# A change to a kernel

A Trainium2 kernel in raw Bass. Each change is traced through the code before it is run; then its result is given, and at the end why.

## The inputs

From the reference program:

~~~python
D_MODEL = 1024
BATCH = 1
SEQ = 1024
DEPTH = 1
DEC_BATCH = 1
DEC_SEQ = 32
PAST_LEN = 512
CHUNK = 64
D_PLE = 256
D_MIX = D_MODEL
D_A = D_MIX // 4
H_A = 4
GMLP_CHUNK = 128
D_B = D_MIX // 4
CONV_W = 3
D_C = D_MIX // 2
H_C = 4
DV_C = D_C // H_C
DK_C = DV_C // 2
GATE_RANK = 16
GATE_TAU = 16.0
D_FF = 2816
EPS = 1e-6
SPLIT_SIZES = (D_A, D_A, D_B, D_B, D_B, H_C * DK_C, H_C * DK_C, D_C, D_C, GATE_RANK)
P_TOT = sum(SPLIT_SIZES)
SPLIT_IDX = tuple(int(s) for s in np.cumsum(SPLIT_SIZES)[:-1])
kernel_name = "hybrid_streaming_gmlp_conv_gla_step"
_drawn_inputs = setup_inputs
def setup_inputs(seed: int = 0) -> dict:
    key = jax.random.key(seed)
    ks = jax.random.split(key, 32)
    def nrm(k, shape, scale=1.0):
        return jax.random.normal(k, shape, jnp.float32) * scale
    def gain(k, shape):
        return 1.0 + 0.05 * jax.random.normal(k, shape, jnp.float32)
    return {
        "x_prompt": nrm(ks[0], (BATCH, SEQ, D_MODEL)),
        "x_sample": nrm(ks[1], (DEC_BATCH, DEC_SEQ, D_MODEL)),
        "p_prompt": nrm(ks[2], (DEPTH, BATCH, SEQ, D_PLE)),
        "p_sample": nrm(ks[3], (DEPTH, DEC_BATCH, DEC_SEQ, D_PLE)),
        "state_conv": nrm(ks[4], (DEPTH, DEC_BATCH, CONV_W - 1, D_B)),
        "state_gla": nrm(ks[5], (DEPTH, DEC_BATCH, H_C, DK_C, DV_C), 0.5),
        "norm_ffn1": gain(ks[6], (DEPTH, D_MODEL)),
        "w_ffn1_gate": nrm(ks[7], (DEPTH, D_MODEL, D_FF), D_MODEL ** -0.5),
        "w_ffn1_up": nrm(ks[8], (DEPTH, D_MODEL, D_FF), D_MODEL ** -0.5),
        "w_ffn1_down": nrm(ks[9], (DEPTH, D_FF, D_MODEL), D_FF ** -0.5),
        "norm_mix": gain(ks[10], (DEPTH, D_MODEL)),
        "w_in": nrm(ks[11], (DEPTH, D_MODEL, P_TOT), D_MODEL ** -0.5),
        "w_s": nrm(ks[12], (DEPTH, H_A, GMLP_CHUNK, GMLP_CHUNK), GMLP_CHUNK ** -0.5),
        "b_s": 1.0 + 0.01 * jax.random.normal(ks[13], (DEPTH, H_A, GMLP_CHUNK), jnp.float32),
        "conv_w": nrm(ks[14], (DEPTH, CONV_W, D_B), CONV_W ** -0.5),
        "w_gate2": nrm(ks[15], (DEPTH, GATE_RANK, H_C * DK_C), GATE_RANK ** -0.5),
        "b_gate2": nrm(ks[16], (DEPTH, H_C * DK_C), 0.1),
        "gla_norm": gain(ks[17], (DEPTH, D_C)),
        "w_o": nrm(ks[18], (DEPTH, D_MIX, D_MODEL), D_MIX ** -0.5),
        "norm_ffn2": gain(ks[19], (DEPTH, D_MODEL)),
        "w_ffn2_gate": nrm(ks[20], (DEPTH, D_MODEL, D_FF), D_MODEL ** -0.5),
        "w_ffn2_up": nrm(ks[21], (DEPTH, D_MODEL, D_FF), D_MODEL ** -0.5),
        "w_ffn2_down": nrm(ks[22], (DEPTH, D_FF, D_MODEL), D_FF ** -0.5),
        "norm_ple": gain(ks[23], (DEPTH, D_MODEL)),
        "w_ple_gate": nrm(ks[24], (DEPTH, D_MODEL, D_MODEL), D_MODEL ** -0.5),
        "w_ple_proj": nrm(ks[25], (DEPTH, D_PLE, D_MODEL), D_PLE ** -0.5),
        "final_norm": gain(ks[26], (D_MODEL,)),
    }
def setup_inputs(seed=0):
    import zlib
    import numpy as np
    out = dict(_drawn_inputs(seed))
    spreads = {}
    factors = {'b_s': 8.0, 'gla_norm': 3.966, 'norm_ffn2': 3.879, 'norm_ple': 8.0}
    for name, (base, spread) in spreads.items():
        noise = np.random.default_rng([zlib.crc32(name.encode()), seed]).standard_normal(out[name].shape)
        drawn = base * np.exp(spread * noise) if base else spread * noise
        out[name] = __import__('jax').numpy.asarray(drawn.astype(out[name].dtype))
    for name, factor in factors.items():
        out[name] = (out[name] * factor).astype(out[name].dtype)
    return out
~~~

## The kernel

This version passes the check below. Parts that the changes do not touch are left out, as marked.

~~~python
from contextlib import ExitStack
import concourse.bass as bass
from concourse import mybir
P = 128
F32 = mybir.dt.float32
F32R = mybir.dt.float32r
ALU = mybir.AluOpType
ACT = mybir.ActivationFunctionType
def hybrid_trunk(nc, a, o):
    (y_prompt, y_sample, conv_prompt, gla_prompt, conv_sample, gla_sample, v_sample) = o
    depth, batch, seq, d_ple = a["p_prompt"].shape
    _, dec_batch, dec, d = a["x_sample"].shape[0:1] + a["x_sample"].shape[0:1] + a["x_sample"].shape[1:]
# ... lines 13 to 21 left out
    heads, dk, dv = a["state_gla"].shape[2:]
    L = 64
    NPAIR = heads // 2
# ... lines 25 to 28 left out
    D_C = heads * dv
# ... lines 30 to 73 left out
    LAST = [slice(0, 3 * P), slice(3 * P, 6 * P), slice(6 * P, T)]
# ... lines 75 to 84 left out
    N_MIX_IN = GL_ROWS // rank + heads + 2
# ... lines 86 to 114 left out
    for n, (idx, only) in enumerate(order):
# ... lines 116 to 132 left out
    with ctx:
# ... lines 134 to 190 left out
        K_, KE, V_, VA, Q_ = 0, 2, 4, 8, 10
        top[0] = RING
        st_a = at("st_a", [P, 10, P])
        st_q = at("st_q", [P, heads, P])
        ke_n = at("ke_n", [P, 2, 2 * P])
        v_n = at("v_n", [P, D_C])
        a_t = at("a_t", [P, heads, P])
        va_n = at("va_n", [P, d_a])
        ws_t = at("ws_t", [P, heads, P])
        bias = at("bias", [P, NPAIR, P])
        s0 = at("s0", [P, NPAIR, P])
        s1 = at("s1", [P, NPAIR, P])
        s_in = at("s_in", [P, NPAIR, P])
        decay = at("decay", [P, NPAIR, 2 * NTILE + 1])
        w2 = at("w2", [P, 2 * P])
        ln = at("ln", [P, 16])
        keep_hi = at("keep_hi", [P, P])
# ... lines 208 to 241 left out
        ws_in = st_q
# ... lines 243 to 248 left out
        or_samples = at("or_samples", [P, heads, dec], F32, RING + 3 * T * 4)
        assert or_samples.manual_sbuf_range[1] <= a_t.manual_sbuf_range[1] and 3 * ZW <= 4 * T
        ps = ctx.enter_context(nc.psum_tensor("ps", [P, 8, 512], F32))
# ... lines 252 to 337 left out
        a_full = sem("a_full")
# ... lines 339 to 342 left out
        a_bounded = sem("a_bounded")
# ... lines 344 to 351 left out
        s0_set = sem("s0_set")
# ... lines 353 to 404 left out
        def x_block(k, t, m=None):
            cs = slice((t - 1) * HT, t * HT)
# ... lines 407 to 476 left out
        def rows_of(t):
            return slice(t * P, min(t * P + P, T))
        def rank_parts(b, m):
            return wh[b][:, :, 0:GL_ROWS].rearrange("p k (c m r) -> p k c m r", c=3, m=2)[:, :, :, m, :]
        def rank_columns(b):
            return wst[b][:, :, 0:rank].unsqueeze(2).broadcast_to([P, KT, 3, rank])
# ... lines 483 to 501 left out
        def fin_columns(t):
            return slice(t * P, min(t * P + P, T))
        def fin_row(t):
            return slice(0, P) if t < NTILE else slice(0, dec)
        def blocks(t):
            return t.rearrange("p (b n) -> p b n", b=NB)
        ROWS = [("norm_ffn1", KT), ("norm_mix", KT), ("norm_ffn2", KT), ("norm_ple", KT),
                ("gla_norm", heads), ("conv_w", 6), ("state_conv", 4), ("b_gate2", 2), ("final_norm", KT)]
# ... lines 510 to 530 left out
        def _(sp):
# ... lines 532 to 546 left out
            def load_down(u, wd):
# ... lines 548 to 550 left out
                sp.dma_start(wpair[u % 2][:, 0:2 * (p1 - p0)],
                             column_tile(wd[:, p0 * 2 * P:p1 * 2 * P], slice(q * 2 * P, q * 2 * P + 2 * P))
# ... lines 553 to 602 left out
            def load_first(n):
                cs = slice((n - 1) * P, n * P)
# ... lines 605 to 613 left out
            load_up(1, ffn_w1[1], slice(0, 2 * P))
# ... lines 615 to 619 left out
            load(u_gl, column_tile(a["w_in"], slice(COL_GL, COL_GL + rank)),
                 dst=wst[u_gl % 2][:, :, 0:rank])
            tiles = [COL_VA, COL_VA + 1, COL_Q, COL_Q + 1, COL_K, COL_K + 1, COL_V, COL_V + 1,
                     COL_V + 2, COL_V + 3] + [COL_B + i for i in range(6)] + [COL_U, COL_U + 1] + \
                    [COL_R + i for i in range(heads)]
            for i, c in enumerate(tiles):
                load(u_va[0] + i, column_tile(a["w_in"], slice(c * P, c * P + P)))
                if i == 1:
# ... lines 628 to 634 left out
                    for h in range(heads):
                        sp.dma_start(bias[64 * (h % 2):64 * (h % 2) + 64, h // 2, :],
                                     a["b_s"][0, h:h + 1, :].broadcast_to([64, P])).then_inc(mix_in, 16)
# ... lines 638 to 642 left out
            sp.wait_ge(s0_set, NTILE)
# ... lines 644 to 656 left out
            for j in range(KT):
                if j == 4:
                    sp.wait_ge(state_out, 16 * N_STATE_OUT)
                    sp.wait_ge(or_full, heads + 1)
                load(u_wo[j], column_tile(a["w_o"], slice(j * P, j * P + P)))
# ... lines 662 to 666 left out
                if j == 5:
                    load_up(UNITS, ffn_w2[0], slice(0, 2 * P))
            sp.wait_ge(full[g_wo[-1][0]], g_wo[-1][1] + 1)
            load_up(UNITS + 1, ffn_w2[1], slice(0, 2 * P))
# ... lines 671 to 674 left out
            for j in range(KT):
                load(u_ple[j], column_tile(a["w_ple_gate"], slice(j * P, j * P + P)))
# ... lines 677 to 694 left out
        def _(pool):
            def add_square(norm, j):
# ... lines 697 to 699 left out
                pool.tensor_tensor(sum_of[norm][:], sum_of[norm][:], sq_of(norm, j)[:], ALU.add
                                   ).then_inc(sq_added, 1)
            def w_sums(u, i=0):
                npair = pairs_of(u)
                m = slice(0, npair)
                first = u % UNITS == 0
                wait_w_pair(pool, u, i=i)
                if not first:
                    pool.wait_ge(prod, made(u - 1, 3, i))
                pool.tensor_tensor(wr_raw[3][:, m], w_block(u, 2, 1, npair), w_block(u, 2, 2, npair), ALU.add
# ... lines 710 to 713 left out
                if not first:
# ... lines 715 to 719 left out
                if not first:
# ... lines 721 to 735 left out
            for m, big in ((keep_hi, 3e38), (keep_lo, -3e38)):
                pool.memset(m[:], big).then_inc(mask_set, 1)
            pool.wait_ge(mask_set, 2)
            for m in (keep_hi, keep_lo):
                pool.memset(m[0:L, L:P], 0.0).then_inc(mask_set, 1)
            pool.wait_ge(mask_set, 4)
            for m in (keep_hi, keep_lo):
# ... lines 743 to 748 left out
            for c in range(NPAIR):
# ... lines 750 to 756 left out
                pool.tensor_tensor(mix[:, K_ + c, :], mix[:, K_ + c, :], r[:], ALU.mult).then_inc(e_r, 1)
            pool.wait_ge(ws_full, 1)
            pool.memset(st_q[:], 0.0).then_inc(zeroed, 1)
            pool.wait_ge(g_cum, 2)
            pool.wait_ge(ke_set, NPAIR)
# ... lines 762 to 774 left out
            for c in range(2):
                pool.memset(zp[:, c, 0:2], 0.0)
                first = row_of["state_conv"] + c
                pool.tensor_copy(zp[:, c, seq + 2:seq + 4], cols[:, first:first + 3:2])
# ... lines 779 to 801 left out
            for h in range(heads - 1):
# ... lines 803 to 806 left out
            for j in range(KT - 1):
                pool.wait_ge(ple_set, j + 1)
                pool.tensor_tensor(x[:, j, :], x[:, j, :], h32[:], ALU.add).then_inc(x_added, 1)
        @block.scalar
        def _(act):
# ... lines 812 to 1089 left out
            for c in range(NPAIR):
# ... lines 1091 to 1103 left out
            for c in range(NPAIR):
# ... lines 1105 to 1107 left out
                act.activation(mix[:, K_ + c, :], mix[:, KE + c, :], ACT.Exp, scale=-1.0 / TAU
# ... lines 1109 to 1112 left out
            def mixers(p, e, w=P):
                t = 2 * p + e
                first = isinstance(t, int) and t == 0
                if first:
# ... lines 1117 to 1121 left out
                for m in range(2):
                    last = act.activation(st_q[64 * m:64 * m + 64, m:heads:2, 0:w],
# ... lines 1124 to 1130 left out
                if not first:
# ... lines 1132 to 1136 left out
                act.activation(mix[:, V_:V_ + heads, bass.ds(t * P, w)],
                               ps[:, 6, :].rearrange("p (h i) -> p h i", h=heads)[:, :, 0:w], ACT.Copy
                               ).then_inc(o_set, 1)
            over_token_tiles(act, mixers)
            def o_square(n):
                if n == 0:
                    act.activation(or_samples[:], mix[:, V_:V_ + heads, seq:T], ACT.Square, scale=float(dv) ** -0.5
# ... lines 1144 to 1149 left out
            def o_log(n):
                act.wait_ge(or_full, n + 1)
                if n == 0:
                    act.activation(or_samples[:].rearrange("p h n -> p (h n)"), ps[:, 6, 0:heads * dec], ACT.Ln,
# ... lines 1154 to 1217 left out
            for j in range(KT):
                if 0 < j < KT - 1:
                    split_hi(u_wo[j + 1])
                if j == KT - 3:
                    act.wait_ge(state_out, 16 * N_STATE_OUT)
                    act.wait_ge(or_full, heads + 1)
# ... lines 1224 to 1332 left out
            def y_rows(t):
                rs = fin_row(t)
# ... lines 1335 to 1338 left out
                if t < FIN_BY_DVE[0]:
                    act.activation(y_out(t)[rs].rearrange("p (b n) -> p b n", b=2), fin_ps(t)[rs], ACT.Copy,
                                   scale=ricol[rs, t:t + 1]).then_inc(fin_act, 1)
                else:
                    act.activation(y_out(t)[rs, d // 2:d], ps[rs, fin_bank(t) + 1, :], ACT.Copy,
                                   scale=ricol[rs, t:t + 1]).then_inc(fin_act, 1)
# ... lines 1345 to 1370 left out
        def _(dve):
# ... lines 1372 to 1394 left out
            def add_square(norm, j):
# ... lines 1396 to 1398 left out
                dve.tensor_tensor(sum_of[norm][:], sum_of[norm][:], sq_of(norm, j)[:], ALU.add
# ... lines 1400 to 1404 left out
            def w_op_lo(u, idx, i=0):
                npair = pairs_of(u)
                m = slice(0, npair)
# ... lines 1408 to 1417 left out
            def w_sum(u, n, i=0):
                npair = pairs_of(u)
                m = slice(0, npair)
                wait_w_pair(dve, u, i=i)
                if n == 1:
                    dve.wait_ge(prod, made(u - 1, 3, i))
                    dve.tensor_tensor(wr_raw[3][:, m], w_block(u, 2, 1, npair), w_block(u, 2, 2, npair), ALU.add
# ... lines 1425 to 1458 left out
            def t2_sum(f, m):
                dve.wait_ge(t3_raw, t3_at(f, m))
                dve.scalar_tensor_tensor(x_op_raw(f, 2)[:, m, :], x_block(1, 1, m), gain(2 * f, 2 * m),
                                         x_op_raw(f, 4 if f == 0 else 2)[:, m, :], ALU.mult, ALU.add
# ... lines 1463 to 1504 left out
            def second_sum(u, v, idx, first, i=0):
# ... lines 1506 to 1508 left out
                dve.tensor_tensor(two(first), product_of(u, idx), two(first), ALU.add).then_inc(dve_rd, 1)
# ... lines 1510 to 1523 left out
            def h_part_lo(u, n, part=None):
# ... lines 1525 to 1529 left out
                low = slice(KP - (p1 - p0) + a, KP - (p1 - p0) + b)
# ... lines 1531 to 1582 left out
            def h_sums(k, i=0):
# ... lines 1584 to 1586 left out
                dve.tensor_tensor(hq[:, 2, :], hq[:, 4, :], hq[:, 0, :], ALU.add).then_inc(t_set, 1)
# ... lines 1588 to 1620 left out
            def add_product(u, idx):
# ... lines 1622 to 1627 left out
                dve.scalar_tensor_tensor(acc_, product_of(u, idx), 0.5, acc_, ALU.mult, ALU.add
# ... lines 1629 to 1901 left out
            rows_ = slice(2 * GLW, 3 * GLW)
# ... lines 1903 to 1905 left out
            rows_ = slice(GLW, 2 * GLW)
# ... lines 1907 to 1909 left out
            def z_min(c):
                s, use = g_z[c]
                dve.wait_ge(z_abs, c + 1)
                dve.tensor_scalar(blocks(mix[:, K_ + c, :]), banks(s),
                                  cols[:, row_of["b_gate2"] + c:row_of["b_gate2"] + c + 1], 0.0,
                                  ALU.add, ALU.min).then_inc(free[s], 1)
            keep(g_va[0], VA)
            z_min(0)
            keep(g_va[1], VA + 1)
            split_lo(u_qkv[1])
            dve.wait_ge(ws_full, 1)
            dve.tensor_copy(ws_t[:], ps[:, 6, :].rearrange("p (h i) -> p h i", h=heads)).then_inc(ws_set, 1)
            z_min(1)
            dve.wait_ge(reset_set, 2)
            for c in range(NPAIR):
                s, use = g_z[c]
                dve.wait_ge(z_log, c + 1)
                dve.wait_ge(free[s], released[s][use])
                dve.tensor_tensor(mix[:, K_ + c, :], mix[:, K_ + c, :], mix[:, KE + c, :], ALU.subtract
                                  ).then_inc(ls_set, 1)
                dve.wait_ge(ls_set, c + 1)
                dve.tensor_tensor_scan(mix[:, KE + c, :], reset[:], mix[:, K_ + c, :], 0.0,
                                       ALU.mult, ALU.add).then_inc(g_cum, 1)
            split_lo(u_qkv[2])
            for c in range(NPAIR):
                dve.wait_ge(e_r, 2 * c + 1)
                src = result(g_qkv[c])
                dve.scalar_tensor_tensor(blocks(mix[:, Q_ + c, :]), src, float(dk) ** -0.5,
                                         blocks(mix[:, Q_ + c, :]), ALU.mult, ALU.mult
                                         ).then_inc(free[g_qkv[c][0]], 1)
                split_lo(u_qkv[3 + c])
            for c in range(NPAIR):
                dve.wait_ge(e_r, 2 * c + 2)
                s, use = g_qkv[2 + c]
                src = result(g_qkv[2 + c])
                dve.tensor_tensor(blocks(mix[:, K_ + c, :]), src, blocks(mix[:, K_ + c, :]), ALU.mult
                                  ).then_inc(free[s], 1)
                dve.wait_ge(free[s], released[s][use])
                dve.tensor_tensor(mix[:, KE + c, 0:seq].rearrange("p (b n) -> p b n", n=L),
                                  mix[:, K_ + c, 0:seq].rearrange("p (b n) -> p b n", n=L),
                                  decay[:, c, 0:2 * NTILE].unsqueeze(2).broadcast_to([P, 2 * NTILE, L]),
                                  ALU.mult)
                dve.tensor_scalar(mix[:, KE + c, seq:T], mix[:, K_ + c, seq:T],
                                  decay[:, c, 2 * NTILE:2 * NTILE + 1], None, ALU.mult).then_inc(ke_set, 1)
                split_lo(u_qkv[5 + c])
            for v in range(heads):
                keep(g_qkv[4 + v], V_ + v)
                if v == 0:
                    split_lo(u_qkv[7])
                if v == 1:
                    split_lo(u_big[0])
            def mixers(p, e, w=P):
                t = 2 * p + e
                first = isinstance(t, int) and t == 0
                sample = w < P
                nblk = 1 if sample else 2
                n = u_big[0] + 1 + e
                dve.wait_ge(w_hi, n + 1 + 2 * p)
                dve.tensor_tensor(wl[n % 2][:], wst[n % 2][:], wh[n % 2][:].bitcast(F32), ALU.subtract
                                  ).then_inc(w_lo, 1)
                va = ps[0:w, 4, 2 * P:4 * P]
                dve.wait_ge(tile_t, t + 1)
                if not first:
                    dve.wait_ge(va_n_set, t)
                dve.bn_stats(ln[0:w, 0:6], va).then_inc(ln_stat, 1)
                if first:
                    dve.wait_ge(zeroed, 2)
                else:
                    dve.wait_ge(ds_full, t)
                dve.wait_ge(ln_stat, t + 1)
                for m in range(nblk):
                    rs = slice(L * m, min(L * m + L, w))
                    last = dve.tensor_copy(ke_n[rs, m, :], ps[rs, 4, 0:2 * P])
                last.then_inc(ke_n_set, 1)
                dve.bn_aggr(ln[0:w, 6:8], ln[0:w, 0:6]).then_inc(ln_mean, 1)
                dve.wait_ge(ln_root, t + 1)
                dve.reciprocal(ln[0:w, 9:10], ln[0:w, 8:9]).then_inc(ln_inv, 1)
                dve.wait_ge(ln_inv, t + 1)
                if not first:
                    dve.wait_ge(gm_full, t)
                dve.tensor_scalar(va_n[0:w, :], va, ln[0:w, 6:7], ln[0:w, 9:10], ALU.subtract, ALU.mult
                                  ).then_inc(va_n_set, 1)
# ... lines 1992 to 2001 stand in the diff
                                  ).then_inc(a_masked, 1)
                before = s_in if sample else s0
                dve.wait_ge(ds_full, t + 1)
                if not first:
                    dve.wait_ge(o_full, t)
                    dve.wait_ge(s0_set, min(t, NTILE) if isinstance(t, int) else t)
# ... lines 2008 to 2014 stand in the diff
                                  ps[:, 3, 0:2 * P].rearrange("p (c n) -> p c n", c=2)[:, :, 0:w],
                                  bias[:, :, 0:w], ALU.add).then_inc(gm_set, 1)
                if not sample:
                    dve.wait_ge(o_full, t + 1)
                    dve.wait_ge(s1_set, t + 1)
                    for c in range(NPAIR):
                        last = dve.scalar_tensor_tensor(s0[:, c, :], s1[:, c, :],
                                                        decay[:, c, bass.ds(2 * t + 1, 1)],
                                                        ps[:, 7, 2 * P + c * P:3 * P + c * P],
                                                        ALU.mult, ALU.add)
                    last.then_inc(s0_set, 1)
                    dve.wait_ge(full[SET_A], g_big[0][1] + 1 + t)
                    dve.tensor_tensor(blocks(late[:, bass.ds(t, 1), :].rearrange("p a n -> p (a n)")),
                                      banks(SET_A), blocks(r[:]), ALU.mult).then_inc(free[SET_A], 1)
            dve.wait_ge(spilled, 16 * (KT + 1))
            dve.wait_ge(mix_in, 16 * N_MIX_IN)
            dve.wait_ge(mask_set, 6)
            over_token_tiles(dve, mixers)
            def scale_r(h):
                src = result(g_r[h])
                if h > 0:
                    dve.wait_ge(yc_set, h)
                else:
                    dve.wait_ge(o_full, NTILE + 1)
                dve.tensor_tensor(blocks(r_gate[:]), src, blocks(r[:]), ALU.mult
                                  ).then_inc(free[g_r[h][0]], 1)
            def o_gain(h):
                return cols[:, row_of["gla_norm"] + h:row_of["gla_norm"] + h + 1]
            def o_norm_samples():
                dve.wait_ge(o_scaled, 1)
                for h in range(heads):
                    o_ = mix[:, V_ + h, seq:T]
                    dve.scalar_tensor_tensor(o_, or_samples[:, h, :], o_gain(h), o_, ALU.mult, ALU.mult)
            def o_norm(h):
                dve.wait_ge(o_scaled, h + 2)
                o_ = mix[:, V_ + h, 0:seq]
                dve.scalar_tensor_tensor(o_, or_tile[(h + 1) % 2], o_gain(h), o_, ALU.mult, ALU.mult
                                         ).then_inc(o_normed, 1)
            def conv(c):
                dve.wait_ge(conv_begun, c + 1)
                for m in range(1, 3):
                    if m > 1:
                        dve.wait_ge(conv_acc, 2 * c + m - 1)
                    tap = row_of["conv_w"] + 2 * m + c
                    dve.scalar_tensor_tensor(cacc, zp[:, c, m:m + ZW - 2], cols[:, tap:tap + 1], cacc,
                                             ALU.mult, ALU.add).then_inc(conv_acc, 1)
            def y_part(k):
                dve.wait_ge(y_hi, k + 1)
                dve.tensor_tensor(xl[:, k, :], y_of(k), xh[:, k, :].bitcast(F32), ALU.subtract
                                  ).then_inc(y_lo, 1)
            scale_r(0)
            conv(0)
            split_lo(u_r[2])
            conv(1)
            o_norm_samples()
            o_norm(0)
            o_norm(1)
            split_lo(u_r[3])
            scale_r(1)
            o_norm(2)
            scale_r(2)
            o_norm(3)
            split_lo(u_wo[0])
            for k in range(5):
                y_part(k)
            scale_r(3)
            for k in range(5, KT - 1):
                y_part(k)
            split_lo(u_wo[1])
            dve.wait_ge(r_silu, heads)
            dve.tensor_tensor(mix[:, V_ + heads - 1, :], mix[:, V_ + heads - 1, :], r_gate[:], ALU.mult
                              ).then_inc(yc_last, 1)
            y_part(KT - 1)
            dve.wait_ge(reloaded, 32)
            for j in range(KT):
                if 0 < j < KT - 1:
                    split_lo(u_wo[j + 1])
                if j == KT - 3:
                    w_op_lo(UNITS, 0)
                    w_op_lo(UNITS, 1)
# ... lines 2095 to 2109 left out
                dve.tensor_tensor(blocks(x[:, j, :]), src, blocks(x[:, j, :]), ALU.add
# ... lines 2111 to 2146 left out
            def p_lo_round(g):
                w = min(4 * P, T - 4 * P * g)
                cs = slice(4 * P * g, 4 * P * g + w)
# ... lines 2150 to 2156 left out
            def final_square_added(j):
# ... lines 2158 to 2160 left out
                dve.tensor_tensor(fin_acc[:], fin_acc[:], fin_sq[:], ALU.add).then_inc(sq_summed, 1)
            for j in range(KT):
                if j == 0:
# ... lines 2164 to 2167 left out
                    wp_part_lo(0, slice(0, P))
# ... lines 2169 to 2180 left out
                if j == 0:
                    wp_part_lo(1, slice(P, d))
# ... lines 2183 to 2194 left out
            def last_tile_added(blk):
# ... lines 2196 to 2203 left out
                dve.tensor_tensor(x[:, KT - 1, cs], x[:, KT - 1, cs], h32[:, cs], ALU.add
# ... lines 2205 to 2208 left out
            def last_square_added(blk):
                cs = LAST[blk]
                dve.wait_ge(sq_and_gain, KT + blk)
                dve.tensor_tensor(fin_acc[:, cs], fin_acc[:, cs], fin_sq[:, cs], ALU.add).then_inc(sq_summed, 1)
            def y_inverse(blk):
                tiles = FIN_TILES[blk]
                cs = slice(tiles[0], tiles[-1] + 1)
                dve.wait_ge(fin_root, blk + 1)
                if blk == NB - 1:
                    dve.reciprocal(ricol[0:dec, NTILE:NTILE + 1], rcol[0:dec, NTILE:NTILE + 1])
                    cs = slice(tiles[0], tiles[-1])
                dve.reciprocal(ricol[:, cs], rcol[:, cs]).then_inc(fin_inv, 1)
            def y_rows(t):
                rs = fin_row(t)
# ... lines 2223 to 2226 left out
                if t not in FIN_BY_ACT:
                    dve.tensor_scalar(y_out(t)[rs].rearrange("p (b n) -> p b n", b=2), fin_ps(t)[rs],
                                      ricol[rs, t:t + 1], None, ALU.mult).then_inc(fin_dve, 1)
                else:
                    dve.tensor_scalar(y_out(t)[rs, 0:d // 2], ps[rs, fin_bank(t), :],
                                      ricol[rs, t:t + 1], None, ALU.mult).then_inc(fin_dve, 1)
# ... lines 2233 to 2251 left out
        def _(pe):
# ... lines 2253 to 2283 left out
            def across(out, inv, c):
                w = out.shape[1]
                return pe.matmul(out, inv[0:w, c:c + 1].broadcast_to([w, P]), ident[0:w, 0:w],
                                 start=True, stop=True)
            def split_means(high, low, bank):
                for b in range(2):
                    cs = slice(b * seq // 2, (b + 1) * seq // 2)
# ... lines 2291 to 2449 left out
                    pe.wait_ge(cols_set, 1)
                earlier = [u for u in range(t) if X_BANKS[u] == X_BANKS[t]]
                if earlier:
                    wait_copied(pe, earlier[-1] + 1)
                w = P if t < NTILE else dec
                src = x_tokens(t)
                for j in range(KT):
                    last = pe.transpose(x_ps(t)[:, j, 0:w], src[:, j * P:j * P + P], ident[0:w, 0:w])
                last.then_inc(xt_full, 1)
            def rows_as_columns(n):
                if n == n_rows:
                    pe.wait_ge(small_in, 16 * (len(ROWS) - 1))
                    pe.wait_ge(cols_set, 1)
                pe.transpose(ps[:, 7 if n == KT else 3, 0:n], rows[0:n, :], ident[0:n, 0:n]).then_inc(rows_t, 1)
            pe.wait_ge(ones_set, 1)
            for _ in range(7):
                pe.matmul(ps[:, 7, 0:P], ones[:], ones[:], start=True, stop=True)
            pe.wait_ge(ones_set, 4)
            x_tile(0)
            pe.wait_ge(gain_in, 16)
            rows_as_columns(KT)
            def keep_busy(n):
                for _ in range(n):
                    pe.matmul(ps[:, 6, 0:P], ones[:], ones[:], start=True, stop=True)
            keep_busy(7)
            for t in range(1, HALF_TILES):
                x_tile(t)
                keep_busy(2 if t < HALF_TILES - 1 else 10)
            ffn(0)
            def project_rank(n, s):
                pe.wait_ge(w_lo, n + 1)
                for k in range(KT):
                    pe.wait_ge(xg_lo, xg_before(1) + k + 1)
                    for x_ in (xh, xl):
                        for blk in range(NB):
                            last = pe.matmul(ps[0:GL_ROWS, SETS[s] + blk, 0:TB], wh[n % 2][:, k, 0:GL_ROWS],
                                             x_[:, k, blk * TB:blk * TB + TB],
                                             start=k == 0 and x_ is xh, stop=k == KT - 1 and x_ is xl)
                    if k == KT - 1:
                        last.then_inc(full[s], 1)
            wait_free(*g_gl)
            project_rank(u_gl, SET_A)
            wait_free(*g_va[0])
            project(u_va[0], SET_B, hooks={2: lambda: norm_means(1)})
            wait_free(*g_va[1])
            def gate_z(c):
                s, use = g_z[c]
                pe.wait_ge(w2_low, 1)
                pe.wait_ge(gl_low, 1)
                wait_free(s, use)
                for blk in range(NB):
                    last = pe.matmul(ps[:, SETS[s] + blk, 0:TB], w2_parts[:, c * P:c * P + P],
                                     gl_parts[:, blk * TB:blk * TB + TB], start=True, stop=True)
                last.then_inc(full[s], 1)
            project(u_va[1], SET_A, hooks={KT - 3: lambda: gate_z(0)})
            pe.wait_ge(ws_masked, 1)
            pe.wait_ge(r_set, 2)
            for h in range(heads):
                last = pe.transpose(ps[:, 6, h * P:h * P + P], ws_in[:, h, :], ident[:])
            last.then_inc(ws_full, 1)
            for i, (u, (s, use)) in enumerate(zip(u_qkv, g_qkv)):
                wait_free(s, use)
                project(u, s, hooks={2: lambda: gate_z(1)} if i == 0 else {})
            pe.wait_ge(ws_set, 1)
            def mixers(p, e, w=P):
                t = 2 * p + e
                first = isinstance(t, int) and t == 0
                sample = w < P
                nblk = 1 if sample else 2
                if first or sample:
                    stat = mix[:, 0:10, t * P:t * P + w]
                else:
                    stat = st_a[:]
                    pe.wait_ge(st_a_set, t)
                def of_pair(bank, c, i0, n):
                    return ps[:, bank, 2 * c * P:2 * c * P + 2 * P].rearrange("p (h i) -> p h i", h=2)[
                        :, :, i0:i0 + n]
                def attention():
                    pe.wait_ge(st_q_set, t + 1)
                    if first:
# ... lines 2530 to 2539 stand in the diff
                else:
                    pe.wait_ge(gm_set, t)
                    pe.wait_ge(va_n_set, t)
                for c in range(2):
                    pe.transpose(ps[0:w, 4, c * P:c * P + P], stat[:, KE + c, :], ident[:])
                for c in range(2):
                    pe.transpose(ps[0:w, 4, 2 * P + c * P:3 * P + c * P], stat[:, VA + c, :], ident[:])
                for h in range(heads):
                    if first and h == heads - 1:
                        pe.wait_ge(free[SET_A], released[SET_A][g_qkv[7][1]])
                    last = pe.transpose(ps[0:w, 3, h * P:h * P + P], stat[:, V_ + h, :], ident[:])
                last.then_inc(tile_t, 1)
                if not first:
                    attention()
                n = u_big[0] + e
                b = n % 2
                pe.wait_ge(w_lo, n + 1 + 2 * p)
                pe.wait_ge(free[SET_A], released[SET_A][g_big[0][1]] - 1 + t)
                def beside(ks):
                    for k in ks:
                        last = three_passes(lambda blk: ps[:, blk, 0:TB], wh[b][:, k, :], wl[b][:, k, :],
                                            xh[:, k, :], xl[:, k, :], range(NB), k == 0, k == KT - 1)
                        if k == KT - 1:
                            last.then_inc(full[SET_A], 1)
# ... lines 2564 to 2575 stand in the diff
                pe.wait_ge(va_n_set, t + 1)
                for h in range(heads):
                    c, q = h // 2, h % 2
                    last = pe.matmul(ps[64 * q:64 * q + 64, 3, c * P:c * P + w],
                                     va_n[0:w, h * 64:h * 64 + 64], ws_t[0:w, h, 0:w],
                                     start=True, stop=True)
                last.then_inc(gm_full, 1)
                beside((3, 4, 5))
                pe.wait_ge(a_masked, t + 1)
                pe.wait_ge(s1_set, t + (0 if sample else 1))
                if not first:
                    pe.wait_ge(o_set, t)
                for h in range(heads):
                    pe.matmul(ps[:, 6, h * P:h * P + w], v_n[0:w, h * P:h * P + P], a_t[0:w, h, 0:w],
                              start=h == 0, stop=False)
                for c in range(NPAIR):
                    for m in range(nblk):
                        state = s_in if sample else (s0, s1)[m]
                        bw = w // nblk
                        last = pe.matmul(of_pair(6, c, m * bw, bw), state[:, c, :],
                                         st_q[:, 2 * c:2 * c + 2, m * bw:m * bw + bw],
                                         start=False, stop=c == NPAIR - 1 and m == nblk - 1)
                last.then_inc(o_full, 1)
                beside((6, 7))
            over_token_tiles(pe, mixers)
            def o_means(n):
                pe.wait_ge(osq_set, n + 1)
                if n == 0:
                    pe.wait_ge(o_set, NTILE + 1)
                    last = pe.matmul(ps[:, 6, 0:heads * dec], ones[:], or_samples[:].rearrange("p h n -> p (h n)"),
                                     start=True, stop=True)
                else:
                    pe.wait_ge(o_log_set, n)
                    last = means(osq, 6)
                last.then_inc(or_full, 1)
            r_hooks = [{0: lambda: o_means(0), 2: lambda: o_means(1), 5: lambda: o_means(2)},
                       {0: lambda: o_means(3), 5: lambda: o_means(4)}, {}]
            for done_with_bank in (gm_set, va_n_set, a_bounded):
                pe.wait_ge(done_with_bank, NTILE + 1)
            for h in range(1, heads):
                wait_free(*g_r[h])
                project(u_r[h], g_r[h][0], hooks=r_hooks[h - 1], tell_used=h == heads - 1)
            for j in range(KT):
                wait_free(*g_wo[j])
                project(u_wo[j], g_wo[j][0], (y_lo, 0) if j == 0 else None, tell_used=j == KT - 1)
            ffn(1)
            def p_round(g):
                if g == 0:
                    pe.wait_ge(p_in, 48)
                elif g == 1:
                    pe.wait_ge(dve_rd, drained(2 * UNITS - 1, 7))
                else:
                    pe.wait_ge(p_lo, 1)
                for t in range(4 * g, min(4 * g + 4, NTILE + 1)):
                    w = P if t < NTILE else dec
                    for c in range(2):
                        last = pe.transpose(p_ps(g)[:, c, t % 4 * P:t % 4 * P + w],
                                            pnat[0:w, t, c * P:c * P + P], ident[0:w, 0:w])
                last.then_inc(p_full, 1)
            def ple_proj(j, blks, bank):
                for c in range(2):
                    last = three_passes(lambda blk: ps[:, bank(blk), 0:TB],
                                        wph[:, c, j * P:j * P + P], wpl[:, c, j * P:j * P + P],
                                        hp_hi[:, c, :], hp_lo[:, c, :], blks, c == 0, c == 1)
                return last
            for j in range(KT - 1):
                wait_free(*g_gate[j])
                if j == 0:
                    pe.wait_ge(dve_rd, drained(2 * UNITS - 1, 6))
                project(u_ple[j], SET_A, (xg_lo, xg_before(3)) if j == 0 else None,
                        {1: lambda: p_round(0), 3: lambda: p_round(1), 5: lambda: p_round(2),
                         6: lambda: (pe.wait_ge(p_lo, 2), norm_means(3))} if j == 0 else {}, norm=3)
                if j == 0:
                    wait_free(*g_proj[0])
                    pe.wait_ge(log_set, 3)
                    pe.wait_ge(p_lo, NROUND)
                    pe.wait_ge(wp_lo, 1)
                else:
                    pe.wait_ge(ple_set, j)
                    pe.wait_ge(wp_lo, 2)
# ... lines 2656 to 2722 left out
def kernel(**inputs):
# ... lines 2724 to 2735 left out
    heads, dk, dv = inputs["state_gla"].shape[2:]
    taps, d_b = inputs["conv_w"].shape[1:]
    d_a = d // 4
    shapes = [(1, seq, d), (batch, dec, d), (depth, 1, taps - 1, d_b), (depth, 1, heads, dk, dv),
              (depth, batch, taps - 1, d_b), (depth, batch, heads, dk, dv), (depth, batch, dec, d_a)]
# ... lines 2741 to 2744 left out
~~~

## The check

Each version is built for the chip and then run in the instruction-level simulator with its race detector on. The run must end, and the outputs must be finite and agree with the reference within bounds. A version can fail by a data race, a semaphore race, a deadlock, NaN or inf, wrong values, a read of memory that it has not written, or a refusal by the build. The simulator fills memory that was never written with NaN and refuses most reads of bytes that still belong to an earlier tile.

## Change 1, to the kernel above

~~~diff
--- before.py
+++ after.py
@@ -1992,10 +1992,11 @@
                 if not first:
                     dve.wait_ge(o_full, t)
                 dve.wait_ge(a_full, t + 1)
-                dve.tensor_tensor(a_t[0:w, :, 0:w],
-                                  ps[:, 5, :].rearrange("p (h i) -> p h i", h=heads)[0:w, :, 0:w],
-                                  keep_hi[0:w, 0:w].unsqueeze(1).broadcast_to([w, heads, w]), ALU.min
-                                  ).then_inc(a_bounded, 1)
+                for q in range(2):
+                    last = dve.tensor_tensor(a_t[0:w, q:heads:2, 0:w],
+                                             ps[:, 5 + 2 * q, 0:2 * P].rearrange("p (c i) -> p c i", c=NPAIR)[0:w, :, 0:w],
+                                             keep_hi[0:w, 0:w].unsqueeze(1).broadcast_to([w, NPAIR, w]), ALU.min)
+                last.then_inc(a_bounded, 1)
                 dve.wait_ge(a_bounded, t + 1)
                 dve.tensor_tensor(a_t[0:w, :, 0:w], a_t[0:w, :, 0:w],
                                   keep_lo[0:w, 0:w].unsqueeze(1).broadcast_to([w, heads, w]), ALU.max
@@ -2008,7 +2009,7 @@
                 for c in range(NPAIR):
                     last = dve.scalar_tensor_tensor(s1[:, c, :], before[:, c, :],
                                                     decay[:, c, bass.ds(2 * t, 1)],
-                                                    ps[:, 7, c * P:c * P + P], ALU.mult, ALU.add)
+                                                    ps[:, 5, 2 * P + c * P:3 * P + c * P], ALU.mult, ALU.add)
                 last.then_inc(s1_set, 1)
                 dve.wait_ge(gm_full, t + 1)
                 dve.tensor_tensor(mix[:, VA:VA + 2, bass.ds(t * P, w)],
@@ -2530,10 +2531,12 @@
                         pe.wait_ge(free[SET_B], released[SET_B][g_qkv[6][1]])
                         pe.wait_ge(ke_set, NPAIR)
                     else:
-                        pe.wait_ge(a_bounded, t)
+                        pe.wait_ge(s0_set, t)
                     for c in range(NPAIR):
-                        last = pe.matmul(of_pair(5, c, 0, w)[0:w], stat[:, K_ + c, 0:w],
-                                         st_q[:, 2 * c:2 * c + 2, 0:w], start=True, stop=True)
+                        for q in range(2):
+                            rs = slice(64 * q, 64 * q + 64)
+                            last = pe.matmul(ps[0:w, 5 + 2 * q, c * P:c * P + w], stat[rs, K_ + c, 0:w],
+                                             st_q[rs, 2 * c + q, 0:w], start=True, stop=True)
                     last.then_inc(a_full, 1)
                 if first:
                     attention()
@@ -2564,12 +2567,11 @@
                 beside((0, 1, 2))
                 pe.wait_ge(ke_n_set, t + 1)
                 pe.wait_ge(v_n_set, t + 1)
-                if not first:
-                    pe.wait_ge(s0_set, t)
+                pe.wait_ge(a_bounded, t + 1)
                 for m in range(nblk):
                     for h in range(heads):
                         c, q = h // 2, h % 2
-                        last = pe.matmul(ps[64 * q:64 * q + 64, 7, (2 * m + c) * P:(2 * m + c + 1) * P],
+                        last = pe.matmul(ps[64 * q:64 * q + 64, 5 + 2 * m, (2 + c) * P:(3 + c) * P],
                                          ke_n[0:w, m, c * P + 64 * q:c * P + 64 * q + 64],
                                          v_n[0:w, h * P:h * P + P], start=True, stop=True)
                 last.then_inc(ds_full, 1)
~~~

### Trace

1. The hunks in order.
 - DVE a: the bound of `a_t` becomes two `tensor_tensor` calls. They read bank 5 (q=0) and bank 7 (q=1), columns 0:256, and write heads `q:heads:2`. `a_bounded` rises once, on the second.
 - DVE b: `s1` takes its product from bank 5, columns 256:512, instead of bank 7, columns 0:256.
 - PE a: `attention()` waits for `s0_set >= t` instead of `a_bounded >= t`. It issues four matmuls over 64 rows, into banks 5 and 7.
 - PE b: before the state products, `s0_set >= t` (not first) is replaced by `a_bounded >= t+1` (every tile). Outputs go to bank `5 + 2*m`, columns `(2+c)*P`.

2. Shapes and values of attention. `heads` is 4, `dk` is 64 and `NPAIR` is 2. ACT writes `st_q[64 * m:64 * m + 64, m:heads:2, 0:w]`, so head 2c+q has its live rows at 64q..64q+63, and `memset(st_q[:], 0.0)` gives the rest. The old product ran over 128 rows with half of them zero. The new one takes `stat[rs, K_ + c, 0:w]` and `st_q[rs, 2 * c + q, 0:w]`, the same 64 live terms. Head 0 lands in bank 5 columns 0:128, head 2 in bank 5 at 128:256, head 1 in bank 7 at 0:128, head 3 in bank 7 at 128:256.

3. Does DVE pick them up in that order? For q=0, `a_t[0:w, 0:4:2, ...]` is heads 0 and 2, against `(c i)` of bank 5. For q=1, heads 1 and 3 come from bank 7. Input, mask and output are all [w, 2, w]. With w=32 the source slice is columns c*128..c*128+31, where the matmul writes `c * P:c * P + w`. Each head is matched. One PSUM input and one SBUF input is within what VectorE may take.

4. Operand legality on PE. Both operands start at partition 0 or 64, a valid row-tile start, and the output starts at partition 0. Each output fits in one bank. Different row tiles must not write one bank at the same time: the 2 KiB banks differ here, as rows 0..63 always write bank 5 and rows 64..127 always bank 7. The Trainium skill's page on PSUM gives that hazard for different row tiles into one bank × quadrant. Four `start=True` calls clear written-bits repeatedly, but every product is a single complete matmul, so no partial sum depends on the bits.

5. State products. With m=0, c=0,1 they go to bank 5 at 256:384 and 384:512. With m=1 they go to bank 7 at the same columns. DVE reads `ps[:, 5, 2 * P + c * P:3 * P + c * P]` for `s1` and the unchanged `ps[:, 7, 2 * P + c * P:3 * P + c * P]` for `s0`. The old m=1 columns were (2+c)*P in bank 7, so `s0` still finds its data. The sample tile has `nblk` 1, writes bank 5 only, and DVE updates only `s1`. All addresses agree.

6. Bank conflict inside one tile, t=0. PE writes attention to banks 5 and 7 and raises `a_full` to 1. DVE waits `a_full >= 1` and reads both banks. Could PE write state products into those banks during the reads? `pe.wait_ge(a_bounded, t + 1)` stands before them. The increment is on the second DVE read only. Is the first finished by then? The skill's TensorE page lists VectorE's queue as strict FIFO, and the q=0 read precedes the q=1 read on it, so the second's completion covers the first. The following `max` waits for `a_bounded >= 1` as well, so both halves of `a_t` are written before it reads.

7. From tile to tile, t=1. `attention()` writes banks 5 and 7 after `s0_set >= 1`. DVE raises `s0_set` once per full tile, after both `s0` reads of bank 7 in tile 0, which follow the `s1` reads of bank 5 and the bounding. One wait therefore covers every earlier DVE read of both banks, including what `a_bounded >= t` covered. A middle tile, t=4, needs 4 increments from tiles 0..3. The sample tile, t=8, needs 8, and tiles 0..7 give exactly 8. The wait removed before the state products is subsumed, because `attention()` comes earlier on PE in every tile that is not first.

8. Is there a cycle? For `s0_set = t`, DVE needs `ds_full`, `gm_full` and `o_full` of tile t-1. PE issues all three before `beside((6, 7))` of that tile, hence before `attention()` of tile t. For `a_bounded = t+1`, DVE needs `w_hi` for the next weights, `tile_t = t+1`, `ds_full = t`, `gm_full = t`, `o_full = t`, `a_full = t+1` and `ln_root = t+1`. PE has issued its part of those before the state products. DVE waits for `ds_full >= t+1` only after bounding and masking. The `ln_root` step is on ACT in lines left out; PE already needs `va_n_set = t+1`, and so `ln_root`, shortly after, before the gating matmuls. The printed lines show no cycle. At t=0 DVE also waits `zeroed`, raised by the pool without these semaphores.

9. First entry to bank 7. Attention of tile 0 now writes it before `ke_n_set` and `v_n_set` are awaited. Who used it before? The row transpose for `n == KT` and the warm-up did, long before. The second half of `norm_means(1)` may use it; its lines are left out. PE waits `r_set >= 2` before the `ws_in` transposes, well ahead of the mixers, and r is made from those means. No printed line between there and the mixers puts anything in bank 7. Bank 5 is in SET_B and is guarded by `pe.wait_ge(free[SET_B], released[SET_B][g_qkv[6][1]])`, unchanged.

10. Leaving the mixers. The r projections reuse SET_B after `gm_set`, `va_n_set` and `a_bounded` reach `NTILE + 1`. Bank 5 now also has the sample's `s1` reads, which come after `a_bounded`. Is that read uncovered? The `gm_set` instruction follows the `s1` updates on the same FIFO queue, so `gm_set >= 9` covers them. Bank 7's last reads, the sample's bounding at q=1, are covered by `a_bounded >= 9`.

11. SBUF hazards. `a_t` is rewritten after `dve.wait_ge(o_full, t)`, which is still above both calls. `st_q` reuse by ACT is in omitted lines; its PE readers stay ahead of `a_full` and `o_full`, as before. `s1` and `s0` keep their waits. Counts of `a_full`, `a_bounded`, `s1_set` and `ds_full` remain one per tile, so waits elsewhere keep their meaning.

12. Weighing: values, columns and counts agree, and no conflict or cycle appears. The riskiest new access is the state product into bank 5 beside the attention scores, closed by `pe.wait_ge(a_bounded, t + 1)`, with its return trip closed by `pe.wait_ge(s0_set, t)`. What remains is bank 7's earlier user in unseen lines. The forecast is a pass.

Verdict before the run: it passes the check (chance of passing: 88 in 100).

### Result

The version passed the check. It also gave the right result on a Trainium2 chip.

## Why change 1 passed

A near version failed with a data race:

~~~text
PsumBankConflict: PSUM bank conflict (core 0): DVE READ(ps) and the earlier PE WRITE(ps) both use PSUM bank 5, partitions 0-31, and nothing orders them: the earlier instruction is PE instruction #6507 and engine DVE is only synchronized with PE instructions through #6477.
Prior Instruction I-9706 :  PE Matmult out=[dt.float32@ps_set+2944:[[4096, 64], [1, 128]]] in=[dt.float32@v_n_124_set+256:[[512, 128], [1, 128]], dt.float32@ke_n_123_set+128:[[512, 128], [1, 64]]] start_tensor_calc=True stop_tensor_calc=True tile_size=(128, 64) tile_position=(0, 0) 
[cut]
~~~

From that version to this one:

~~~diff
--- before.py
+++ after.py
@@ -2532,5 +2532,5 @@
                         pe.wait_ge(ke_set, NPAIR)
                     else:
-                        pe.wait_ge(a_bounded, t)
+                        pe.wait_ge(s0_set, t)
                     for c in range(NPAIR):
                         for q in range(2):
@@ -2568,6 +2568,5 @@
                 pe.wait_ge(ke_n_set, t + 1)
                 pe.wait_ge(v_n_set, t + 1)
-                if not first:
-                    pe.wait_ge(s0_set, t)
+                pe.wait_ge(a_bounded, t + 1)
                 for m in range(nblk):
                     for h in range(heads):
~~~

Attention and state products now share banks 5 and 7. Scores fill columns 0:256 and state products fill 256:512. The easiest break is therefore a PE write beside a DVE read at other columns. The PSUM skill page makes two engines in one bank × quadrant a conflict whatever the columns, and the message applies that rule.

In this version `pe.wait_ge(a_bounded, t + 1)` stands before the state products, so both bounding reads are over first. `pe.wait_ge(s0_set, t)` in `attention()` holds the next scores until the reads for `s1` (bank 5) and `s0` (bank 7) are over.

Beside `ke_n_set` and `v_n_set`, which DVE and ACT raise without regard to the bounding reads, the near version had only `s0_set >= t` before the state products, and not even that on the first tile. Its message names the PE write at offset 2944 = 5*512 + 384, which is bank 5, m=0, c=1. The 64-wide `ke_n` operand and the output at partition 0 make it h=2.

The DVE read is not named. It is likely the q=0 bounding read, which waits for `a_full`, an increment that PE posts before the state products, and for nothing that follows this tile's state products. The `s1` read, by contrast, waits for `ds_full >= t + 1`.

The near version's `a_bounded >= t` in `attention()` also left the `s0` reads of bank 7 uncovered against the next scores. The `s1` reads of bank 5 were covered, because PE waits for `gm_set >= t` earlier in the tile and DVE raises `gm_set` after them. No run shows the `s0` pair.

The trace in hindsight. The forecast was right. Step 6 decided it: it found the state-product write beside the bounding reads and closed it with the very line that the near version lacks. Step 7 closed the return trip; its counts stand, with 8 increments of `s0_set` from tiles 0..7 and 8 needed at the sample tile. Steps 8 and 9 rested partly on left-out lines: the ACT side of `ln_root`, and the user of bank 7 before tile 0. The pass settles both for the simulator, and the chip run also ended with the right result. Steps 6 and 10 take one `then_inc` to cover earlier reads on DVE's strict FIFO queue; the checker accepted this.

To carry over. When a change packs two products into one PSUM bank at separate columns, check that waits order each PE write into the bank against the other engine's reads of the other product, in the same tile and from the tile before.
